# A change to a kernel

A Trainium2 kernel in Tile for eight cores. Each change is traced through the code before it is run; then its result is given, and at the end why.

## The inputs

From the reference program:

~~~python
D_MODEL = 2048
BATCH = 1
SEQ = 512
DEPTH = 1
POOL_WINDOWS = (2, 4, 8, 16)
POOL_GROUPS = 4
POOL_GROUP_DIM = D_MODEL // 16
POOL_WIDTH = POOL_GROUPS * POOL_GROUP_DIM
GDN_HEAD_DIM = 128
GDN_HEADS = (3 * D_MODEL // 8) // GDN_HEAD_DIM
GDN_WIDTH = GDN_HEADS * GDN_HEAD_DIM
GDN_CONV = 4
GDN_CHUNK = 64
LRU_BLOCK_DIM = 128
LRU_WIDTH = D_MODEL - POOL_WIDTH - GDN_WIDTH
LRU_BLOCKS = LRU_WIDTH // LRU_BLOCK_DIM
LRU_CONV = 4
LRU_C = 8.0
IN_SIZES = (POOL_WIDTH, GDN_WIDTH, GDN_WIDTH, GDN_WIDTH, GDN_WIDTH, GDN_HEADS, GDN_HEADS, LRU_WIDTH, LRU_WIDTH)
IN_COLS = POOL_WIDTH + 4 * GDN_WIDTH + 2 * GDN_HEADS + 2 * LRU_WIDTH
D_FF = 3 * D_MODEL
FFN_CONV = 3
EPS = 1e-6
kernel_name = 'hymba_pool_gdn_rglru_convffn'
~~~

The reference program's inputs, by name, type and shape, before any split over the cores:

~~~text
x: bfloat16 [1, 512, 2048]
norm1_w: bfloat16 [1, 2048]
w_in: bfloat16 [1, 2048, 5132]
pool_w: bfloat16 [1, 4, 128, 128]
pool_b: bfloat16 [1, 4, 128]
pool_scale: bfloat16 [1, 512]
gdn_conv_w: bfloat16 [1, 4, 2304]
gdn_a_log: bfloat16 [1, 6]
gdn_dt_bias: bfloat16 [1, 6]
gdn_norm_w: bfloat16 [1, 128]
lru_conv_w: bfloat16 [1, 4, 768]
lru_conv_b: bfloat16 [1, 768]
lru_wa: bfloat16 [1, 6, 128, 128]
lru_ba: bfloat16 [1, 768]
lru_wx: bfloat16 [1, 6, 128, 128]
lru_bx: bfloat16 [1, 768]
lru_lambda: bfloat16 [1, 768]
w_out: bfloat16 [1, 2048, 2048]
norm2_w: bfloat16 [1, 2048]
ffn_up: bfloat16 [1, 2048, 12288]
ffn_conv_w: bfloat16 [1, 3, 6144]
ffn_down: bfloat16 [1, 6144, 2048]
final_norm_w: bfloat16 [2048]
~~~

## The kernel

This version passes the check below. Parts that the changes do not touch are left out, as marked.

~~~python
import numpy as np
import ml_dtypes
from concourse import mybir
import concourse.bass as bass
from concourse.mybir import AluOpType as A, ActivationFunctionType as F
BF = mybir.dt.bfloat16
F32 = mybir.dt.float32
GROUPS = [list(range(8))]
ALL8 = ("core_a", "core_b", "hbm")
LEVELS = (1, 2, 4, 8, 16, 32, 64)
EPS = 1e-6
def input_shard_spec():
    return {
        "x": (None, ALL8, None),
        "w_out": (None, None, ALL8),
        "ffn_down": (None, ALL8, None),
        "ffn_conv_w": (None, None, ALL8),
    }
def const_tables():
    p = np.arange(128)[:, None]
    q = np.arange(128)[None, :]
    ident = (p == q)
    cb1 = np.stack([ident, p <= q], 1).astype(ml_dtypes.bfloat16)
    masks = []
    for b in LEVELS:
        masks.append(((p // b) % 2 == 0) & (q // b == p // b + 1))
    for b in LEVELS[:-1]:
        masks.append(((q // b) % 2 == 0) & (p // b == q // b + 1))
    cb2 = np.stack(masks, 1).astype(ml_dtypes.bfloat16)
    sel = np.zeros((128, 4, 64))
    for j in range(4):
        for k in range(128):
            sel[k, j, 4 * (k % 16) + j] = 1
    m16 = np.zeros((128, 64), np.float32)
    for a in range(64):
        for b in range(64):
            if a // 4 == b // 4:
                m16[a, b] = 1
    m8 = (p // 8 == q // 8).astype(np.float32)
    absel = np.zeros((12, 6, 2), np.float32)
    for h in range(6):
        absel[h, h, 0] = 1
        absel[6 + h, h, 1] = 1
    band = np.zeros((8, 128, 3, 256))
    for c in range(8):
        w, base, t0 = (2, 4, 8, 16)[c % 4], 192 * (c // 4), 256 * (c // 4)
        for t in range(t0, t0 + 256):
            for s in range(max(0, t - w + 1), t + 1):
                band[c, (s - base) % 128, (s - base) // 128, t - t0] += 1.0 / min(t + 1, w)
            band[c, (t - base) % 128, (t - base) // 128, t - t0] -= 1
    return dict(cb1=cb1, cb2=cb2, sel=sel.astype(ml_dtypes.bfloat16), m16=m16, m8=m8, absel=absel,
                band=band.astype(ml_dtypes.bfloat16))
def kernel(tc, ins, outs):
    nc = tc.nc
    out = outs[0][0]
    V, S, G, T = nc.vector, nc.scalar, nc.gpsimd, nc.tensor
    dma = nc.sync.dma_start
    tabs = {k: nc.inline_tensor(v, name="tab_" + k) for k, v in const_tables().items()}
    pid = nc.sync.partition_id()
    h6 = pid % 6
    p4 = pid % 4
    vpid = nc.vector.partition_id()
    vhalf = vpid // 4
    win = ins["w_in"][0].rearrange("(k p) f -> p k f", p=128)
    up = ins["ffn_up"][0].rearrange("(k p) f -> p k f", p=128)
    with (
        tc.sbuf_pool(name="keep", bufs=1) as keep,
        tc.psum_pool(name="ps", bufs=1) as pp,
        tc.manual_schedule(engines={mybir.EngineType.Activation, mybir.EngineType.SP, mybir.EngineType.PE, mybir.EngineType.DVE, mybir.EngineType.Pool}),
    ):
        cnt = [0]
        def bank(i, dtype=F32, shape=None):
            cnt[0] += 1
            if shape is None:
                shape = [128, 512] if dtype == F32 else [128, 1024]
            return pp.tile(shape, dtype, name="bk%d_%d" % (i, cnt[0]), tag="bank%d" % i)
        rot = [0]
        def mm(dtype=F32, shape=None, at=None):
            rot[0] = (rot[0] + 1) % 4 if at is None else at
            return bank(rot[0], dtype, shape)
        fixed = {"k": 1, "xr": 2, "q": 1, "v": 3, "gr": 2, "z": 2}
        cfixed = {"k": 3, "xr": 0, "q": 1, "v": 3}
        kt = lambda shape, dtype, name: keep.tile(shape, dtype, name=name, tag=name)
        cb1 = kt([128, 2, 128], BF, "cb1")
        ident, trib = cb1[:, 0, :], cb1[:, 1, :]
        ones = kt([128, 128], BF, "ones")[:]
        onesf = kt([128, 128], F32, "onesf")[:]
        sel = kt([128, 4, 64], BF, "sel")
        m16 = kt([64, 64], F32, "m16")
        absel = kt([12, 2], F32, "absel")
        eps_t = kt([128, 5], F32, "eps_t")
        prmA = kt([16, 128], BF, "prmA")
        prmB = kt([25, 128], BF, "prmB")
        n1r = kt([16, 128], BF, "n1r")
        n1 = kt([128, 16], F32, "n1")
        PA = kt([128, 16], F32, "PA")
        PT = kt([128, 25], F32, "PT")
        y2_all = kt([128, 16, 512], BF, "y2_all")
        yl_all = y2_all[:, 0:8]
        yp_all = y2_all[:, 8:12].rearrange("p a f -> p (a f)").rearrange("p (r t) -> p r t", r=8)
        n2r = kt([2, 128], BF, "n2r")
        yg_all = kt([128, 2, 8, 256], BF, "yg_all")
        x1_all = [kt([128, 2, 8, 256], BF, "x1_all0"), kt([128, 8, 512], BF, "x1_all1")]
        ss_all = kt([8, 512], F32, "ss_all")
        xr64 = kt([64, 8, 256], BF, "xr64")
        xo = kt([64, 8, 256], BF, "xo")
        wout = kt([128, 16, 256], BF, "wout")
        upw = [[kt([128, 16, 256], BF, "upw%d_%d" % (gv, i)) if i < 1 else None for i in range(3)] for gv in range(2)]
        x1T = kt([128, 2, 512], BF, "x1T")
        early_cm = tc.sbuf_pool(name="early", bufs=1, reuse_waits="tile")
        early = early_cm.__enter__()
        shared = {"xt": "P0", "dua": "P0", "la": "P0", "ssr": "P0", "dla": "P1",
                  "m2": "P1", "sq": "P2", "tr": "P2", "nth": "P3", "wab": "P3",
                  "lnm": "P4", "lno": "P4", "lnt_k": "P4", "bi": "P5", "x1q": "P5", "yp": "tq",
                  "w_k": "W0", "w_gr": "W0", "w_xr": "W1", "w_z": "W1", "w_q": "W2", "w_pool": "W2",
                  "uT": "rk_k", "u": "sqt_k", "dT": "tv", "kkb": "dg2", "osq": "LB8", "th": "s_k", "tz": "skb", "tk": "kbT", "hh": "ti",
                  "qd": "raw_k", "sqt_q": "hTm0", "yg0": "UB32", "pob": "LB16", "yl": "LB32", "egI": "hTm1", "ro": "UB2", "gz": "UB4", "ogt": "UB8", "x1s0": "LB1", "x1s1": "LB2", "ggr": "UB16", "mh": "LB4"}
        et = lambda shape, dtype, name: early.tile(shape, dtype, name=name, tag=shared.get(name, name))
        xt = et([128, 1024], BF, "xt")
        wab = et([128, 16, 12], BF, "wab")
        wb = {n: et([128, 16, 128], BF, "w_" + n) for n in ("q", "k", "v", "xr")}
        cb2 = et([128, 13, 128], BF, "cb2")
        band = et([128, 3, 256], BF, "band")
        poolw = et([128, 128], BF, "poolw")
        wawx = et([128, 2, 128], BF, "wawx")
        alog = et([128, 2], BF, "alog")
        hTm = [et([128, 4, 2, 64], BF, "hTm%d" % i) for i in range(2)]
        hT = [et([128, 8, 8, 64], BF, "hT%d" % i) for i in range(2)]
        ab_all = et([12, 8, 64], F32, "ab_all")
        rs = et([128, 8, 64], F32, "rs")
        xin = ins["x"][0]
        for h in range(2):
            dma(out=xt[64 * h:64 * h + 64, :], in_=xin[:, 1024 * h:1024 * h + 1024])
        S.dma_start(out=cb1[:], in_=tabs["cb1"][:, :, :])
        S.dma_start(out=n1r[:], in_=ins["norm1_w"][0].rearrange("(k p) -> k p", p=128))
        S.preload_act_table_set("natural_log_exp_and_others")
        c0 = 128 * h6
        dma(out=wab[:], in_=win[:, :, 3584:3596])
        dma(out=wb["k"][:], in_=win[:, :, bass.ds(1280 + 128 * h6, 128)])
        dma(out=prmA[0:12, :], in_=ins["gdn_conv_w"][0].rearrange("t (j h c) -> t j h c", j=3, c=128)[:, :, bass.ds(h6, 1), :].rearrange("t j a c -> (t j a) c"))
        dma(out=prmA[12:16, :], in_=ins["lru_conv_w"][0][:, bass.ds(c0, 128)])
        dma(out=absel[:], in_=tabs["absel"][:, bass.ds(h6, 1), :].rearrange("p a b -> p (a b)"))
        dma(out=alog[:, 0:1], in_=ins["gdn_a_log"][0:1, bass.ds(h6, 1)].partition_broadcast(128).rearrange("p a b -> p (a b)"))
        dma(out=alog[:, 1:2], in_=ins["gdn_dt_bias"][0:1, bass.ds(h6, 1)].partition_broadcast(128).rearrange("p a b -> p (a b)"))
        def load_up(gv, i, t):
            dma(out=t[:], in_=up[:, :, bass.ds(6144 * gv + 256 * i + 768 * pid, 256)])
        def load_w(name, src):
            wb[name] = et([128, 16, 128], BF, "w_" + name)
            dma(out=wb[name][:], in_=src)
        G.memset(onesf, 1.0)
        G.memset(ones, 1.0)
        V.memset(eps_t[:, 4:5], 4 * EPS)
        V.memset(eps_t[:, 0:1], EPS)
        V.memset(eps_t[:, 1:2], 1.0)
        V.memset(eps_t[:, 2:3], float(np.log(0.25)))
        V.memset(eps_t[:, 3:4], 512 * EPS * EPS)
        eps1, one1, lnquart, epsq, eps4 = (eps_t[:, i:i + 1] for i in range(5))
        cc_cm = tc.collective(
            replica_groups=GROUPS,
            shared_outs=[hT[0][:], hT[1][:], rs[:], ab_all[:], xo[:], yl_all, yp_all, yg_all[:], x1_all[0][:], x1_all[1][:], ss_all[:]],
            sems=13)
        cc = cc_cm.__enter__()
        sems = iter(cc.sems)
        def bcast(dst, src, **kw):
            s = next(sems)
            inc = cc.remote_dma_broadcast_einops(dst, src, remote_sem=s, **kw)
            cc.wait_inc(s, inc, acquire=[dst])
        sq = et([128, 1024], BF, "sq")
        ssx = et([128, 1], F32, "ssx")
        fold = et([128, 64], F32, "fold")
        fss = et([128, 64], F32, "fss")
        lrs = et([128, 64], F32, "lrs")
        rso = et([128, 64], F32, "rso")
        S.activation(sq[:], xt[:], F.Square, accum_out=ssx[:])
        V.tensor_tensor(fold[:], ident[:, 0:64], ident[:, 64:128], A.add)
        pst = [bank(6, BF), bank(4, BF)]
        pn = bank(5, BF)
        for b in range(8):
            T.transpose(pst[b // 4][:, 128 * (b % 4):128 * (b % 4) + 128], xt[:, 128 * b:128 * b + 128], ident)
            if b == 3:
                T.transpose(pn[:, 0:16], n1r[:], ident[0:16, 0:16])
        V.tensor_copy(n1[:], pn[:, 0:16])
        n1v = n1[:].rearrange("p (h b) -> p b h", h=2)
        for i in range(2):
            V.tensor_tensor(hTm[i][:], pst[i][:, 0:512].rearrange("p (b h r) -> p b h r", b=4, h=2),
                            n1v[:, 4 * i:4 * i + 4, :].unsqueeze(3).to_broadcast([128, 4, 2, 64]), A.mult)
        for i in range(2):
            bcast(hT[i][:], hTm[i][:].rearrange("p b h r -> p (b h) r"), repeat="R p k f -> S p R k f")
        pwarm = bank(3)
        def warm(n):
            for _ in range(n):
                T.matmul(pwarm[:], lhsT=ident, rhs=xt[:, 0:512], start=True, stop=True)
        warm(3)
        V.tensor_scalar(fss[:], fold[:], ssx[:], None, A.mult)
        pss0 = bank(5)
        T.matmul(pss0[:, 0:64], lhsT=onesf, rhs=fss[:], start=True, stop=True)
        S.activation(lrs[:], pss0[:, 0:64], F.Ln, scale=1.0 / 2048, bias=eps1)
        S.activation(rso[:], lrs[:], F.Exp, scale=-0.5)
        bcast(rs[:], rso[:], repeat="R p f -> S p R f")
        psab = bank(7)
        for k in range(16):
            T.matmul(psab[0:12, 0:64], lhsT=wab[:, k, :], rhs=hTm[(k % 8) // 4][:, k % 4, k // 8, :], start=(k == 0), stop=(k == 15))
        warm(9)
        abm = et([12, 64], F32, "abm")
        V.tensor_tensor(abm[:], psab[0:12, 0:64], rso[0:12, :], A.mult)
        bcast(ab_all[:], abm[:], repeat="R p f -> S p R f")
        rsf = rs[:].rearrange("p r f -> p (r f)")
        for r, nm in ((1, "lru_conv_b"), (2, "lru_ba"), (3, "lru_bx"), (4, "lru_lambda")):
            dma(out=prmB[r:r + 1, :], in_=ins[nm][0:1, bass.ds(c0, 128)])
        dma(out=prmB[0:1, :], in_=ins["gdn_norm_w"][0:1, :])
        dma(out=prmB[5:6, :], in_=ins["pool_b"][0][bass.ds(p4, 1), :])
        dma(out=prmB[6:7, :], in_=ins["pool_scale"][0:1, bass.ds(128 * p4, 128)])
        dma(out=prmB[7:25, :], in_=ins["ffn_conv_w"][0].rearrange("t (m c) -> (t m) c", c=128))
        V.tensor_copy(wb["xr"][0:1, 0, 0:1], abm[0:1, 0:1])
        dma(out=wb["xr"][:], in_=win[:, :, bass.ds(3596 + 128 * h6, 128)])
        dma(out=cb2[:], in_=tabs["cb2"][:, :, :])
        dma(out=wb["q"][:], in_=win[:, :, bass.ds(512 + 128 * h6, 128)])
        dma(out=wb["v"][:], in_=win[:, :, bass.ds(2048 + 128 * h6, 128)])
        dma(out=wawx[:, 0, :], in_=ins["lru_wa"][0][bass.ds(h6, 1)].rearrange("a p c -> (a p) c"))
        dma(out=wawx[:, 1, :], in_=ins["lru_wx"][0][bass.ds(h6, 1)].rearrange("a p c -> (a p) c"))
        pprm = bank(5, BF)
        T.transpose(pprm[:, 0:16], prmA[:], ident[0:16, 0:16])
        V.tensor_copy(PA[:], pprm[:, 0:16])
        dg = et([128, 16, 128], BF, "dg")
        for j in (1, 0, 2):
            for t in range(4):
                V.tensor_scalar(dg[:, 4 * j + t, :], ident, PA[:, 3 * t + j:3 * t + j + 1], None, A.mult)
        for t in range(4):
            V.tensor_scalar(dg[:, 12 + t, :], ident, PA[:, 12 + t:13 + t], None, A.mult)
        col = lambda i: PT[:, i:i + 1]
        raw = {}
        for n in ("k", "q", "v", "xr"):
            raw[n] = et([128, 515], BF, "raw_" + n)
            G.memset(raw[n][:, 0:3], 0.0)
        pj = {}
        korder = [k for i in range(2) for k in range(16) if (k % 8) // 4 == i]
        def proj_part(n, a, b):
            if a == 0:
                pj[n] = mm(at=fixed.get(n))
            for i in range(a, b):
                k = korder[i]
                T.matmul(pj[n][:], lhsT=wb[n][:, k, :], rhs=hT[(k % 8) // 4][:, :, (k % 4) * 2 + k // 8, :], start=(i == 0), stop=(i == 15))
        def evac_raw(n):
            dst = raw[n][:, 3:515] if n in ("k", "q", "v", "xr") else raw[n][:]
            V.tensor_tensor(dst, pj[n][:], rsf, A.mult)
        pcv_ = {}
        def conv4(name, j):
            p = mm(at=cfixed[name])
            for t in range(4):
                T.matmul(p[:], lhsT=dg[:, 4 * j + t, :], rhs=raw[name][:, t:t + 512], start=(t == 0), stop=(t == 3))
            pcv_[name] = p
        units = []
        def xr_done():
            load_w("z", win[:, :, bass.ds(2816 + 128 * h6, 128)])
            dma(out=xr64[:], in_=xin.rearrange("r (s f) -> r s f", s=8))
        rsw = et([128, 5, 64], F32, "rsw")
        hTw = [et([128, 5, 8, 64], BF, "hTw%d" % i) for i in range(2)]
        def q_done():
            for i in range(2):
                if i == 0:
                    dma(out=rsw[:], in_=rs[:, bass.ds(3 * (pid // 4), 5), :])
                dma(out=hTw[i][:], in_=hT[i][:, bass.ds(3 * (pid // 4), 5), :, :])
            load_w("pool", win[:, :, bass.ds(128 * p4, 128)])
            dma(out=band[:], in_=tabs["band"][bass.ds(pid, 1)].rearrange("a p b c -> (a p) b c"))
            dma(out=poolw[:], in_=ins["pool_w"][0][bass.ds(p4, 1)].rearrange("a p c -> (a p) c"))
            dma(out=wout[:], in_=ins["w_out"][0].rearrange("(k p) f -> p k f", p=128))
            dma(out=n2r[:], in_=ins["norm2_w"][0].rearrange("(k p) -> k p", p=128)[bass.ds(2 * pid, 2), :])
            dma(out=sel[:], in_=tabs["sel"][:, :, :])
            dma(out=m16[:], in_=tabs["m16"][0:64, :])
            for gv in range(2):
                load_up(gv, 0, upw[gv][0])
        xc = et([128, 512], BF, "xc")
        gr = et([128, 512], BF, "gr")
        gw = et([128, 512], F32, "gw")
        zz = et([128, 512], BF, "zz")
        raw["gr"], raw["z"] = gr, zz
        uT = et([128, 320], BF, "uT")
        pg2 = {}
        def gates():
            for i, n in enumerate(("r", "i")):
                pg2[n] = mm(at=2 if n == "r" else 0)
                T.matmul(pg2[n][:], lhsT=wawx[:, i, :], rhs=xc[:], start=True, stop=True)
        def pool_part(a, b):
            if a == 0:
                pj["pool"] = mm(at=1)
            for i in range(a, b):
                k = korder[i]
                T.matmul(pj["pool"][:, 0:320], lhsT=wb["pool"][:, k, :], rhs=hTw[(k % 8) // 4][:, :, (k % 4) * 2 + k // 8, :],
                         start=(i == 0), stop=(i == 15))
        def conv_part(name, j, a, b):
            if a == 0:
                pcv_[name] = mm(at=cfixed[name])
            for t in range(a, b):
                T.matmul(pcv_[name][:], lhsT=dg[:, 4 * j + t, :], rhs=raw[name][:, t:t + 512], start=(t == 0), stop=(t == 3))
        U2 = lambda n, i, done=None: lambda: (proj_part(n, 2 * i, 2 * i + 2), done() if done and i == 7 else None)
        U8 = lambda n, done=None: [U2(n, i, done) for i in range(8)]
        C2 = lambda n, j: [lambda: conv_part(n, j, 0, 2), lambda: conv_part(n, j, 2, 4)]
        vv_, gg_, zz_ = U8("v"), U8("gr"), U8("z")
        cv_ = C2("v", 2)
        units += U8("xr", xr_done) + U8("q", q_done) + vv_[:2] + C2("xr", 3) + vv_[2:4] + [gates] + C2("q", 0) + vv_[4:] + gg_[:3]
        units += cv_ + gg_[3:] + [lambda a=a: pool_part(a, a + 2) for a in range(0, 16, 2)] + zz_
        ui = [0]
        def fill(n):
            for _ in range(n):
                units[ui[0]]()
                ui[0] += 1
        proj_part("k", 0, 12)
        gs = et([128, 20, 4], F32, "gs")
        gb = et([128, 3, 4], BF, "gb")
        gcol = lambda i: gs[:, i, :]
        pab = bank(4)
        abf = ab_all[:].rearrange("p r f -> p (r f)")
        pabv = pab[:, 0:8].rearrange("p (n c) -> p n c", c=2)
        proj_part("k", 12, 16)
        for n in range(4):
            T.matmul(pabv[:, n, :], lhsT=abf[:, 128 * n:128 * n + 128], rhs=absel[:], start=True, stop=True)
        fill(2)
        load_w("gr", win[:, :, bass.ds(4364 + 128 * h6, 128)])
        al = et([128, 4], F32, "al")
        XA, XN, AB, E1, L1, SPL, GG, GC, GL, NB, EB, BE, EG, KBS, KDS, EGL, VBS, GH = range(18)
        V.tensor_copy(al[:, 0:2], alog[:])
        S.activation(al[:, 2:3], al[:, 0:1], F.Exp)
        V.tensor_scalar(gcol(XA), pabv[:, :, 0], al[:, 1:2], None, A.add)
        V.tensor_scalar(gcol(NB), pabv[:, :, 1], -1.0, 80.0, A.mult, A.min)
        V.tensor_scalar(gcol(XN), gcol(XA), -1.0, None, A.mult)
        V.tensor_tensor(gcol(AB), gcol(XA), gcol(XN), A.max)
        V.tensor_scalar(al[:, 3:4], al[:, 2:3], -1.0, None, A.mult)
        evac_raw("k")
        S.activation(gcol(E1), gcol(AB), F.Exp, scale=-1.0)
        S.activation(gcol(EB), gcol(NB), F.Exp)
        S.activation(gcol(L1), gcol(E1), F.Ln, bias=one1)
        S.preload_act_table_set("exp_and_others")
        V.scalar_tensor_tensor(gcol(SPL), gcol(XA), 0.0, gcol(L1), A.max, A.add)
        V.tensor_scalar(gcol(GG), gcol(SPL), al[:, 3:4], None, A.mult)
        V.tensor_copy(gb[:, 0, :], gcol(GG))
        V.tensor_copy(gcol(GH), gb[:, 0, :])
        V.tensor_tensor(gb[:, 1, :], gcol(GG), gcol(GH), A.subtract)
        V.tensor_scalar(gcol(EB), gcol(EB), 1.0, None, A.add)
        V.reciprocal(gcol(BE), gcol(EB))
        V.tensor_copy(gb[:, 2, :], gcol(BE))
        conv4("k", 1)
        pg = bank(5)
        for i in range(2):
            T.matmul(pg[:, 0:4], lhsT=trib, rhs=gb[:, i, :], start=(i == 0), stop=(i == 1))
        for i in range(2):
            T.matmul(pg[:, 4:8], lhsT=ones, rhs=gb[:, i, :], start=(i == 0), stop=(i == 1))
        pgr = bank(6)
        for n in range(4):
            for i in range(2):
                T.matmul(pgr[:, 128 * n:128 * n + 128], lhsT=gb[:, i, n:n + 1].to_broadcast([128, 128]), rhs=trib, start=(i == 0), stop=(i == 1))
        pbr = bank(7)
        for n in range(4):
            T.matmul(pbr[:, 128 * n:128 * n + 128], lhsT=gb[:, 2, n:n + 1].to_broadcast([128, 128]), rhs=ident, start=True, stop=True)
        V.tensor_copy(gs[:, GC:GC + 2, :], pg[:, 0:8].rearrange("p (a b) -> p a b", a=2))
        fill(1)
        tk = et([128, 512], BF, "tk")
        sk = et([128, 512], BF, "s_k")
        S.activation(tk[:], pcv_["k"][:], F.Tanh, scale=0.5)
        S.preload_act_table_set("natural_log_exp_and_others")
        V.scalar_tensor_tensor(sk[:], tk[:], 1.0, pcv_["k"][:], A.add, A.mult)
        def l2norm_a(n, src, bk):
            sqt = et([128, 512], BF, "sqt_" + n)
            V.tensor_tensor(sqt[:], src[:], src[:], A.mult)
            pss = bank(bk)
            T.matmul(pss[:], lhsT=ones, rhs=sqt[:], start=True, stop=True)
            return pss
        pssk = l2norm_a("k", sk, 4)
        dua = et([128, 4, 128], F32, "dua")
        dla = et([128, 4, 128], F32, "dla")
        skb = et([128, 512], BF, "skb")
        for n in range(4):
            V.tensor_scalar(dla[:, n, :], pgr[:, 128 * n:128 * n + 128], gs[:, GC, n:n + 1], 0.0, A.subtract, A.max)
        relu_u = lambda n: S.activation(dua[:, n, :], pgr[:, 128 * n:128 * n + 128], F.Relu, scale=-1.0, bias=gs[:, GC, n:n + 1])
        V.tensor_tensor(skb[:], sk[:], pbr[:], A.mult)
        fill(2)
        pprm2 = mm(BF, at=0)
        T.transpose(pprm2[:, 0:25], prmB[:], ident[0:25, 0:25])
        V.tensor_copy(PT[:], pprm2[:, 0:25])
        V.tensor_tensor(gcol(KDS), gcol(GL), gcol(GC), A.subtract)
        lp = et([128, 8], F32, "lp")
        hb = et([128, 4], F32, "hb")
        V.tensor_scalar(lp[:, 0:1], col(4), -1.0, None, A.mult)
        V.tensor_tensor(lp[:, 1:2], lp[:, 0:1], col(4), A.max)
        V.tensor_scalar(hb[:, 0:2], PT[:, 2:4], 0.5, None, A.mult)
        V.tensor_scalar(hb[:, 2:3], PT[:, 0:1], 0.5, None, A.mult)
        V.tensor_tensor(hb[:, 3:4], PT[:, 5:6], PT[:, 6:7], A.mult)
        DU = et([128, 4, 128], BF, "DU")
        DL = et([128, 4, 128], BF, "DL")
        DUi = et([128, 4, 128], BF, "DUi")
        eGr = et([128, 512], BF, "eGr")
        bc4 = lambda m: m.unsqueeze(1).to_broadcast([128, 4, 128])
        lnt = et([128, 512], F32, "lnt_k")
        rk = et([128, 512], BF, "rk_k")
        fill(4)
        S.activation(lnt[:], pssk[:], F.Ln, bias=eps4)
        S.activation(rk[:], lnt[:], F.Exp, scale=-0.5)
        kT = et([128, 512], BF, "n_k")
        kbT = et([128, 512], BF, "kbT")
        V.tensor_tensor(kT[:], sk[:], rk[:], A.mult)
        V.tensor_tensor(kbT[:], skb[:], rk[:], A.mult)
        S.activation(DL[:], dla[:], F.Exp, scale=-1.0)
        for n in range(4):
            relu_u(n)
        S.activation(DU[:], dua[:], F.Exp, scale=-1.0)
        pkkL, pkkU = bank(5), bank(4)
        for n in range(4):
            c = slice(128 * n, 128 * n + 128)
            T.matmul(pkkL[:, c], lhsT=kbT[:, c], rhs=kT[:, c], start=True, stop=True)
        for n in range(4):
            c = slice(128 * n, 128 * n + 128)
            T.matmul(pkkU[:, c], lhsT=kT[:, c], rhs=kbT[:, c], start=True, stop=True)
        kkb = et([128, 4, 128], BF, "kkb")
        S.activation(kkb[:], pkkU[:].rearrange("p (n t) -> p n t", n=4), F.Copy)
        pkt = bank(7, BF)
        for n in range(4):
            c = slice(128 * n, 128 * n + 128)
            T.transpose(pkt[:, c], kT[:, c], ident)
        UB, LB = {}, {}
        for b in LEVELS[:-1]:
            UB[b] = et([128, 4, 128], BF, "UB%d" % b)
            LB[b] = et([128, 4, 128], BF, "LB%d" % b)
        U = et([128, 4, 128], BF, "U")
        L = et([128, 4, 128], BF, "L")
        R = et([128, 4, 128], BF, "R")
        Rt = et([128, 4, 128], BF, "Rt")
        LB[64] = L
        def lblock(e, b):
            e.tensor_tensor(LB[b][:], L[:], bc4(cb2[:, 7 + LEVELS.index(b), :]), A.mult)
        def ublock(e, b):
            e.tensor_tensor(UB[b][:], U[:], bc4(cb2[:, LEVELS.index(b), :]), A.mult)
        V.tensor_tensor(L[:], pkkL[:].rearrange("p (n t) -> p n t", n=4), DL[:], A.mult)
        lblock(V, 1)
        V.tensor_tensor(Rt[:], bc4(ident), LB[1][:], A.subtract)
        V.tensor_tensor(U[:], kkb[:], DU[:], A.mult)
        ublock(V, 1)
        V.tensor_tensor(R[:], bc4(ident), UB[1][:], A.subtract)
        for b in (2, 4, 8, 16, 32):
            lblock(G, b)
            ublock(G, b)
        G.memset(L[0:64, :, :], 0.0)
        G.memset(L[64:128, :, 64:128], 0.0)
        ktok = et([128, 4, 128], BF, "ktok")
        S.activation(ktok[:], pkt[:, 0:512].rearrange("p (n t) -> p n t", n=4), F.Copy)
        S.activation(lp[:, 2:3], lp[:, 1:2], F.Exp, scale=-1.0)
        S.activation(lp[:, 3:4], lp[:, 2:3], F.Ln, bias=one1)
        S.activation(eGr[:], pgr[:], F.Exp)
        S.activation(gcol(EG), gcol(GC), F.Exp)
        S.activation(gcol(KDS), gcol(KDS), F.Exp)
        S.activation(gcol(EGL), gcol(GL), F.Exp)
        S.preload_act_table_set("exp_and_others")
        V.tensor_tensor(gcol(KBS), gcol(BE), gcol(EG), A.mult)
        V.tensor_scalar(gcol(VBS), gcol(BE), 0.5, None, A.mult)
        V.scalar_tensor_tensor(lp[:, 4:5], lp[:, 0:1], 0.0, lp[:, 3:4], A.max, A.add)
        V.tensor_scalar(lp[:, 5:6], lp[:, 4:5], -4.0, None, A.mult)
        V.tensor_scalar(lp[:, 6:7], lp[:, 4:5], 4.0, None, A.mult)
        kv = et([128, 4, 256], BF, "kv")
        kd = et([128, 4, 128], BF, "kd")
        egI = et([128, 4, 128], BF, "egI")
        pb3 = lambda i: gs[:, i, :].unsqueeze(2).to_broadcast([128, 4, 128])
        fill(7)
        def inv_level(b, f1, f2, a1=None, d1=None, mid=None, d2=None):
            last = b == 64
            rows = R[:].rearrange("p n (j two b) -> p n j two b", two=2, b=b)
            rowst = Rt[:].rearrange("p n (j two b) -> p n j two b", two=2, b=b)
            py = bank(4, F32)
            pyv = py[:, 0:256].rearrange("p (n j b) -> p n j b", n=4, b=b)
            for n in range(4):
                T.matmul(pyv[:, n], lhsT=LB[b][:, n, :], rhs=rows[:, n, :, 1, :], start=True, stop=True)
            y = et([128, 4, 64], BF, "y%d" % (LEVELS.index(b) % 2))
            S.activation(y[:].rearrange("p n f -> p (n f)"), py[:, 0:256], F.Copy)
            if not last:
                pz = bank(5, F32)
                pzv = pz[:, 0:256].rearrange("p (n j b) -> p n j b", n=4, b=b)
                for n in range(4):
                    T.matmul(pzv[:, n], lhsT=UB[b][:, n, :], rhs=rowst[:, n, :, 0, :], start=True, stop=True)
                z = et([128, 4, 64], BF, "z%d" % (LEVELS.index(b) % 2))
                V.tensor_copy(z[:].rearrange("p n f -> p (n f)"), pz[:, 0:256])
            fill(f1)
            if a1:
                a1()
            if d1:
                d1()
            p1 = bank(6, F32)
            for n in range(4):
                T.matmul(p1[:, 64 * n:64 * n + 64], lhsT=Rt[:, n, :], rhs=y[:, n, :], start=True, stop=True)
            if not last:
                p2 = bank(7, F32)
                for n in range(4):
                    T.matmul(p2[:, 64 * n:64 * n + 64], lhsT=R[:, n, :], rhs=z[:, n, :], start=True, stop=True)
            V.tensor_tensor(rows[:, :, :, 1, :], rows[:, :, :, 1, :],
                            p1[:, 0:256].rearrange("p (n j b) -> p n j b", n=4, b=b), A.subtract)
            if not last:
                V.tensor_tensor(rowst[:, :, :, 0, :], rowst[:, :, :, 0, :],
                                p2[:, 0:256].rearrange("p (n j b) -> p n j b", n=4, b=b), A.subtract)
            if mid:
                mid()
            fill(f2)
            if d2:
                d2()
        tq, q2, tv, v2 = (et([128, 512], BF, n) for n in ("tq", "q2", "tv", "v2"))
        tr = et([128, 512], F32, "tr")
        ti = et([128, 512], BF, "ti")
        nth = et([128, 512], F32, "nth")
        la = et([128, 512], F32, "la")
        m2 = et([128, 512], F32, "m2")
        ixc = et([128, 512], BF, "ixc")
        qd = et([128, 512], BF, "qd")
        sqq = et([128, 512], BF, "sqt_q")
        att = et([128, 4, 128], BF, "att")
        mh = et([128, 512], BF, "mh")
        lnm = et([128, 512], F32, "lnm")
        bi = et([128, 512], F32, "bi")
        hh = et([128, 512], BF, "hh")
        th = et([128, 512], BF, "th")
        tz = et([128, 512], BF, "tz")
        st = {}
        def l2_a1():
            S.activation(xc[:], pcv_["xr"][:], F.Identity, bias=col(1))
        def l4_a1():
            S.activation(tr[:], pg2["r"][:], F.Tanh, scale=0.5, bias=hb[:, 0:1])
            S.activation(ti[:], pg2["i"][:], F.Tanh, scale=0.5, bias=hb[:, 1:2])
        def l4_d2():
            V.scalar_tensor_tensor(ixc[:], ti[:], 1.0, xc[:], A.add, A.mult)
            S.activation(tq[:], pcv_["q"][:], F.Tanh, scale=0.5)
        def l8_a1():
            S.activation(la[:], tr[:], F.Exp, scale=lp[:, 5:6], bias=lp[:, 5:6])
            S.activation(nth[:], tr[:], F.Tanh, scale=lp[:, 6:7], bias=lp[:, 6:7])
            G.tensor_tensor(m2[:], la[:], la[:], A.mult)
            G.tensor_tensor(m2[:], m2[:], nth[:], A.mult)
            G.tensor_tensor(m2[:], m2[:], nth[:], A.add)
            G.tensor_scalar(m2[:], m2[:], 1e-18, None, A.max)
        def l8_d1():
            V.scalar_tensor_tensor(q2[:], tq[:], 1.0, pcv_["q"][:], A.add, A.mult)
        def l16_a1():
            S.activation(sqq[:], q2[:], F.Square, scale=0.128)
            S.activation(tv[:], pcv_["v"][:], F.Tanh, scale=0.5)
            S.preload_act_table_set("natural_log_exp_and_others")
        def l16_d1():
            V.tensor_tensor(qd[:], q2[:], eGr[:], A.mult)
            V.tensor_tensor(DUi[:], DU[:], bc4(trib), A.mult)
            G.tensor_tensor(kv[:, :, 0:128], ktok[:], pb3(KBS), A.mult)
            bcast(xo[:], xr64[:], rearrange="R p S f -> S p R f")
        def l16_mid():
            st["pat"] = mm(at=0)
            for n in range(4):
                c = slice(128 * n, 128 * n + 128)
                T.matmul(st["pat"][:, c], lhsT=kT[:, c], rhs=q2[:, c], start=True, stop=True)
        def l16_d2():
            V.tensor_tensor(att[:], st["pat"][:].rearrange("p (n t) -> p n t", n=4), DUi[:], A.mult)
            V.scalar_tensor_tensor(v2[:], tv[:], 1.0, pcv_["v"][:], A.add, A.mult)
        def l32_a1():
            st["pvt"] = pvt = mm(BF, at=3)
            for n in range(4):
                c = slice(128 * n, 128 * n + 128)
                T.transpose(pvt[:, c], v2[:, c], ident)
            S.activation(lnm[:], m2[:], F.Ln)
            S.activation(mh[:], lnm[:], F.Exp, scale=0.5, bias=lnquart)
            S.preload_act_table_set("exp_and_others")
        def l32_d1():
            evac_raw("gr")
            V.tensor_tensor(kv[:, :, 128:256], st["pvt"][:, 0:512].rearrange("p (n t) -> p n t", n=4), pb3(VBS), A.mult)
            G.memset(mh[:, 0:1], 0.25)
            G.tensor_tensor(bi[:], mh[:], ixc[:], A.mult)
            G.tensor_tensor(kd[:], ktok[:], pb3(KDS), A.mult)
        cg = float(np.sqrt(2.0 / np.pi))
        def l32_d2():
            S.activation(gw[:], gr[:], F.Square, scale=float(np.sqrt(0.044715 * cg)))
        def l64_a1():
            for n in range(1, 3):
                S.activation(egI[:, n, :], ident, F.Copy, scale=gs[:, EGL, n:n + 1])
        def l64_d1():
            V.tensor_tensor_scan(hh[:], la[:], bi[:], 0.0, A.mult, A.add)
        yl = et([128, 512], BF, "yl")
        gr, zz = raw["gr"], raw["z"]
        inv_level(2, 2, 2, None, lambda: evac_raw("xr"), None, l2_a1)
        inv_level(4, 3, 3, l4_a1, lambda: evac_raw("q"), None, l4_d2)
        inv_level(8, 3, 3, l8_a1, l8_d1, None, lambda: evac_raw("v"))
        inv_level(16, 3, 3, l16_a1, l16_d1, l16_mid, l16_d2)
        inv_level(32, 3, 3, l32_a1, l32_d1, None, l32_d2)
        inv_level(64, 3, 3, l64_a1, l64_d1)
        V.scalar_tensor_tensor(gw[:], gw[:], cg, gr[:], A.add, A.mult)
        S.activation(th[:], gw[:], F.Tanh)
        V.tensor_tensor(uT[:], pj["pool"][:, 0:320], rsw[:].rearrange("p r f -> p (r f)"), A.mult)
        pw = [bank(4), bank(5)]
        wcu = et([128, 4, 256], BF, "wcu")
        for n in range(4):
            T.matmul(pw[n // 2][:, 256 * (n % 2):256 * (n % 2) + 256], lhsT=R[:, n, :], rhs=kv[:, n, :], start=True, stop=True)
        S.activation(wcu[:, 0:2, :], pw[0][:].rearrange("p (n t) -> p n t", n=2), F.Copy)
        V.scalar_tensor_tensor(gr[:], th[:], 1.0, gr[:], A.add, A.mult)
        V.tensor_copy(wcu[:, 2:4, :], pw[1][:].rearrange("p (n t) -> p n t", n=2))
# ... lines 591 to 596 left out
        AT = et([128, 2, 128], BF, "AT")
        for n in (1, 2):
            T.matmul(pA[:, 128 * n - 128:128 * n], lhsT=wc(n), rhs=kd[:, n, :], start=True, stop=True)
        V.tensor_tensor(AT[:], egI[:, 1:3, :], pA[:, 0:256].rearrange("p (n t) -> p n t", n=2), A.subtract)
        st_ps = [bank(7), bank(4), bank(7)]
        SS = et([128, 3, 128], BF, "SS")
        def state(n):
            T.matmul(st_ps[n][:, 0:128], lhsT=kd[:, n, :], rhs=uc(n), start=True, stop=(n == 0))
            if n:
                T.matmul(st_ps[n][:, 0:128], lhsT=AT[:, n - 1, :], rhs=SS[:, n - 1, :], start=False, stop=True)
            V.tensor_copy(SS[:, n, :], st_ps[n][:, 0:128])
# ... lines 608 to 620 left out
        Qe = et([128, 3, 128], BF, "Qe")
        V.tensor_tensor(Qe[:], qd[:, 128:512].rearrange("p (n t) -> p n t", n=3), pQ[:, 0:384].rearrange("p (n t) -> p n t", n=3), A.subtract)
        fill(2)
        state(2)
        evac_raw("z")
        pd = mm(at=3)
        for n in range(3):
# ... lines 628 to 645 left out
        yp = et([128, 256], BF, "yp")
        V.tensor_scalar(yp[:], py_[:, 0:256], col(5), col(6), A.add, A.mult)
        bcast(yp_all, yp[:], repeat="R p f -> S p R f")
        po1 = [bank(4), bank(7)]
        pieces = [(0, 0, 256), (0, 256, 256), (1, 0, 512)]
        def out_res(p):
            m, t0, tn = pieces[p]
            for r in range(tn // 64):
                T.matmul(po1[p][:, 64 * r:64 * r + 64], lhsT=xo[:, t0 // 64 + r, 128 * m:128 * m + 128], rhs=ident[0:64, 0:64], start=(r == 0), stop=False)
        def out_add(p, base, n, src, stop=False):
            m, t0, tn = pieces[p]
            for j in range(n):
                T.matmul(po1[p][:, 0:tn], lhsT=wout[:, base + j, 128 * m:128 * m + 128], rhs=src(j, t0, tn), start=False, stop=(stop and j == n - 1))
# ... lines 659 to 671 left out
        og = et([128, 512], BF, "ogt")
        V.scalar_tensor_tensor(og[:], pob[:], hb[:, 2:3], zz[:], A.mult, A.mult)
        yg = [et([128, 256], BF, "yg%d" % h) for h in range(2)]
        for h in range(2):
# ... lines 676 to 706 left out
        def up_mm(f, gv, m, h=None):
            for r in range(8):
                w = upw[gv][f // 2][:, 2 * r + m, 128 * (f % 2):128 * (f % 2) + 128]
                if m == 1:
                    T.matmul(pf[f, gv][:], lhsT=w, rhs=x1_all[1][:, r, :], start=False, stop=(r == 7))
                elif h is None:
                    T.matmul(pf[f, gv][:].rearrange("p (h t) -> p h t", h=2), lhsT=w, rhs=x1_all[0][:, :, r, :], start=(r == 0), stop=False)
                else:
                    T.matmul(pf[f, gv][:, 256 * h:256 * h + 256], lhsT=w, rhs=x1_all[0][:, h, r, :], start=(h == 0 and r == 0), stop=False)
# ... lines 716 to 732 left out
        lt = lambda shape, dtype, name: late.tile(shape, dtype, name=name, tag=name)
# ... lines 734 to 751 left out
        dma(out=down[:], in_=ins["ffn_down"][0].rearrange("(k p) f -> p k f", p=128))
        dma(out=m8[:], in_=tabs["m8"][:, :])
        for i in range(16):
            dma(out=fnw8[8 * i:8 * i + 8, :], in_=ins["final_norm_w"].rearrange("(c f) -> c f", c=8))
            dma(out=fnw[4 * i:4 * i + 4, :], in_=ins["final_norm_w"].rearrange("(j f) -> j f", j=4))
        act = [lt([128, 512], BF, "act%d" % f) for f in range(6)]
        for f in range(6):
# ... lines 759 to 763 left out
            if f == 2:
# ... lines 765 to 775 left out
                V.tensor_copy(x1r[:].rearrange("p i c -> p (i c)"), px[:])
                V.tensor_copy(x1pad[:, bass.ds(vpid * 256, 256)], x1r[:, 3, :])
            todo = [(g, v, m, h) for m, h in ((1, None),) for g in range(2) for v in range(2)] if f == 1 else [(f, v, m, None) for v in range(2) for m in range(2)]
            for t in todo:
                up_mm(*t)
        for f in range(6):
# ... lines 782 to 784 left out
            V.tensor_tensor(gp[:, 2:514], pgv[0][:], r2[:], A.mult)
            w3 = lambda t: col(7 + 6 * t + f)
            cv = lt([128, 512], BF, "cv%d" % (f % 2))
            V.tensor_scalar(cv[:], gp[:, 2:514], w3(2), None, A.mult)
# ... lines 789 to 797 left out
        with tc.collective(replica_groups=GROUPS, shared_outs=e3v + [e3[3]] + [t[:] for t in e4 + e4h], sems=12) as cc:
# ... lines 799 to 825 left out
            def send(t):
                part = parts[t]
                own = part[:, bass.ds(vpid * 256, 256)]
                V.tensor_tensor(own, own, x1r[:, t, :], A.add)
                s = next(sems)
                inc = cc.remote_dma_broadcast_einops(e3v[t], part[:].rearrange("p (c f) -> p c f", c=8), remote_sem=s, rearrange="R (S i) c f -> S (i c) R f")
                cc.wait_inc(s, inc, acquire=[e3v[t]])
            def mid_a(t):
                a1 = lt([128, 4, 256], F32, "a1")
                fs = lt([128, 4], F32, "gs%d" % t)
                V.tensor_tensor(a1[:], e3v[t][:, 0:4], e3v[t][:, 4:8], A.add)
                V.tensor_tensor(a1[:, 0:2], a1[:, 0:2], a1[:, 2:4], A.add)
                V.tensor_tensor(a1[:, 0], a1[:, 0], a1[:, 1], A.add)
                S.activation(a1[:, 2], a1[:, 0], F.Square, accum_out=fs[:, 0:1])
                fins[t] = (a1, fs)
# ... lines 841 to 853 left out
            def final_a(t):
                pf = fins[t] = bank(4 + 2 * (t % 2))
                for j in range(4):
                    T.matmul(pf[0:64, :], lhsT=sel[:, j, :], rhs=e3[t][:, 512 * j:512 * j + 512], start=(j == 0), stop=(j == 3))
                fs = lt([64, 4], F32, "fs%d" % t)
                fsq = lt([64, 512], BF, "fsq%d" % (t % 2))
                S.activation(fsq[:], pf[0:64, :], F.Square, accum_out=fs[:, 0:1])
                fins[t] = (pf, fs)
# ... lines 862 to 891 left out
~~~

## The check

Each version is built for the chip and then run in the instruction-level simulator with its race detector on. The run must end, and the outputs must be finite and agree with the reference within bounds. A version can fail by a data race, a semaphore race, a deadlock, NaN or inf, wrong values, a read of memory that it has not written, or a refusal by the build. The simulator fills memory that was never written with NaN and refuses most reads of bytes that still belong to an earlier tile. Tile gives a tile its slot at its first write; tiles of one tag take their slots in the order in which the code first writes them, while other ready work may be reordered; a deadlock over slots is found when the kernel is built. The race detector takes semaphore waits and drains, with what follows from them, as order. Queue order serves between TensorE's matmuls and transposes, except in the row-tile case below; on another engine it does not order a compute instruction's write after an earlier compute instruction's read, whatever the distance. It also counts as data races, when nothing orders them, two engines on one PSUM bank and 32-partition quadrant, reads included; two matmuls from different row tiles of one tiling mode into one bank and quadrant; and two Pool instructions in which different Q7 cores both read or both write the same 16 partitions, the cores being counted from each operand's start partition. A wait on an engine's compute instruction covers its earlier compute instructions. Most reads of SBUF or PSUM bytes last written under another tensor's name are refused, padding included.

## Change 1, to the kernel above

~~~diff
--- before.py
+++ after.py
@@ -186,11 +186,11 @@
                             n1v[:, 4 * i:4 * i + 4, :].unsqueeze(3).to_broadcast([128, 4, 2, 64]), A.mult)
         for i in range(2):
             bcast(hT[i][:], hTm[i][:].rearrange("p b h r -> p (b h) r"), repeat="R p k f -> S p R k f")
-        pwarm = bank(3)
         def warm(n):
+            pwarm = bank(0)
             for _ in range(n):
                 T.matmul(pwarm[:], lhsT=ident, rhs=xt[:, 0:512], start=True, stop=True)
-        warm(3)
+        warm(4)
         V.tensor_scalar(fss[:], fold[:], ssx[:], None, A.mult)
         pss0 = bank(5)
         T.matmul(pss0[:, 0:64], lhsT=onesf, rhs=fss[:], start=True, stop=True)
@@ -205,16 +205,16 @@
         V.tensor_tensor(abm[:], psab[0:12, 0:64], rso[0:12, :], A.mult)
         bcast(ab_all[:], abm[:], repeat="R p f -> S p R f")
         rsf = rs[:].rearrange("p r f -> p (r f)")
+        V.tensor_copy(wb["xr"][0:1, 0, 0:1], abm[0:1, 0:1])
+        dma(out=wb["xr"][:], in_=win[:, :, bass.ds(3596 + 128 * h6, 128)])
+        dma(out=cb2[:], in_=tabs["cb2"][:, :, :])
+        dma(out=wb["q"][:], in_=win[:, :, bass.ds(512 + 128 * h6, 128)])
         for r, nm in ((1, "lru_conv_b"), (2, "lru_ba"), (3, "lru_bx"), (4, "lru_lambda")):
             dma(out=prmB[r:r + 1, :], in_=ins[nm][0:1, bass.ds(c0, 128)])
         dma(out=prmB[0:1, :], in_=ins["gdn_norm_w"][0:1, :])
         dma(out=prmB[5:6, :], in_=ins["pool_b"][0][bass.ds(p4, 1), :])
         dma(out=prmB[6:7, :], in_=ins["pool_scale"][0:1, bass.ds(128 * p4, 128)])
         dma(out=prmB[7:25, :], in_=ins["ffn_conv_w"][0].rearrange("t (m c) -> (t m) c", c=128))
-        V.tensor_copy(wb["xr"][0:1, 0, 0:1], abm[0:1, 0:1])
-        dma(out=wb["xr"][:], in_=win[:, :, bass.ds(3596 + 128 * h6, 128)])
-        dma(out=cb2[:], in_=tabs["cb2"][:, :, :])
-        dma(out=wb["q"][:], in_=win[:, :, bass.ds(512 + 128 * h6, 128)])
         dma(out=wb["v"][:], in_=win[:, :, bass.ds(2048 + 128 * h6, 128)])
         dma(out=wawx[:, 0, :], in_=ins["lru_wa"][0][bass.ds(h6, 1)].rearrange("a p c -> (a p) c"))
         dma(out=wawx[:, 1, :], in_=ins["lru_wx"][0][bass.ds(h6, 1)].rearrange("a p c -> (a p) c"))
@@ -314,7 +314,11 @@
         proj_part("k", 12, 16)
         for n in range(4):
             T.matmul(pabv[:, n, :], lhsT=abf[:, 128 * n:128 * n + 128], rhs=absel[:], start=True, stop=True)
+        evac_raw("k")
+        warm(3)
+        conv4("k", 1)
         fill(2)
+        warm(2)
         load_w("gr", win[:, :, bass.ds(4364 + 128 * h6, 128)])
         al = et([128, 4], F32, "al")
         XA, XN, AB, E1, L1, SPL, GG, GC, GL, NB, EB, BE, EG, KBS, KDS, EGL, VBS, GH = range(18)
@@ -325,7 +329,6 @@
         V.tensor_scalar(gcol(XN), gcol(XA), -1.0, None, A.mult)
         V.tensor_tensor(gcol(AB), gcol(XA), gcol(XN), A.max)
         V.tensor_scalar(al[:, 3:4], al[:, 2:3], -1.0, None, A.mult)
-        evac_raw("k")
         S.activation(gcol(E1), gcol(AB), F.Exp, scale=-1.0)
         S.activation(gcol(EB), gcol(NB), F.Exp)
         S.activation(gcol(L1), gcol(E1), F.Ln, bias=one1)
@@ -338,7 +341,6 @@
         V.tensor_scalar(gcol(EB), gcol(EB), 1.0, None, A.add)
         V.reciprocal(gcol(BE), gcol(EB))
         V.tensor_copy(gb[:, 2, :], gcol(BE))
-        conv4("k", 1)
         pg = bank(5)
         for i in range(2):
             T.matmul(pg[:, 0:4], lhsT=trib, rhs=gb[:, i, :], start=(i == 0), stop=(i == 1))
@@ -364,6 +366,7 @@
             pss = bank(bk)
             T.matmul(pss[:], lhsT=ones, rhs=sqt[:], start=True, stop=True)
             return pss
+        warm(2)
         pssk = l2norm_a("k", sk, 4)
         dua = et([128, 4, 128], F32, "dua")
         dla = et([128, 4, 128], F32, "dla")
@@ -375,15 +378,6 @@
         fill(2)
         pprm2 = mm(BF, at=0)
         T.transpose(pprm2[:, 0:25], prmB[:], ident[0:25, 0:25])
-        V.tensor_copy(PT[:], pprm2[:, 0:25])
-        V.tensor_tensor(gcol(KDS), gcol(GL), gcol(GC), A.subtract)
-        lp = et([128, 8], F32, "lp")
-        hb = et([128, 4], F32, "hb")
-        V.tensor_scalar(lp[:, 0:1], col(4), -1.0, None, A.mult)
-        V.tensor_tensor(lp[:, 1:2], lp[:, 0:1], col(4), A.max)
-        V.tensor_scalar(hb[:, 0:2], PT[:, 2:4], 0.5, None, A.mult)
-        V.tensor_scalar(hb[:, 2:3], PT[:, 0:1], 0.5, None, A.mult)
-        V.tensor_tensor(hb[:, 3:4], PT[:, 5:6], PT[:, 6:7], A.mult)
         DU = et([128, 4, 128], BF, "DU")
         DL = et([128, 4, 128], BF, "DL")
         DUi = et([128, 4, 128], BF, "DUi")
@@ -402,6 +396,15 @@
         for n in range(4):
             relu_u(n)
         S.activation(DU[:], dua[:], F.Exp, scale=-1.0)
+        V.tensor_copy(PT[:], pprm2[:, 0:25])
+        V.tensor_tensor(gcol(KDS), gcol(GL), gcol(GC), A.subtract)
+        lp = et([128, 8], F32, "lp")
+        hb = et([128, 4], F32, "hb")
+        V.tensor_scalar(lp[:, 0:1], col(4), -1.0, None, A.mult)
+        V.tensor_tensor(lp[:, 1:2], lp[:, 0:1], col(4), A.max)
+        V.tensor_scalar(hb[:, 0:2], PT[:, 2:4], 0.5, None, A.mult)
+        V.tensor_scalar(hb[:, 2:3], PT[:, 0:1], 0.5, None, A.mult)
+        V.tensor_tensor(hb[:, 3:4], PT[:, 5:6], PT[:, 6:7], A.mult)
         pkkL, pkkU = bank(5), bank(4)
         for n in range(4):
             c = slice(128 * n, 128 * n + 128)
~~~

### Trace

1. Hunks in order.
 - (a) `pwarm = bank(3)` becomes `pwarm = bank(0)` inside `warm`, so each call makes a new tile of tag bank0; the first call goes from 3 matmuls to 4.
 - (b) The `wb["xr"]` marker copy and the xr, cb2 and q loads move ahead of the `prmB` loads on the SP queue.
 - (c) `evac_raw("k")`, `warm(3)` and `conv4("k", 1)` now stand before `fill(2)`, with `warm(2)` after it. This touches banks 1, 3, 0 and 2.
 - (d), (e) The old `evac_raw("k")` and `conv4("k", 1)` go.
 - (f) `warm(2)` is added before `pssk` (bank 0, `xt`).
 - (g), (h) The PT copy, KDS, `lp` and `hb` move from after the `pprm2` transpose to after the DU exponential.

2. Does a late warm read `xt` after its slot has gone? Tag P0 holds `xt`, `dua`, `la` and `ssr`. The last warm is (f), written before `dua = et(...)`. The first write of `dua` is `relu_u(0)`, later still, after `fill(4)` and the DL exponential. That write must wait for the warm matmuls, which wait for nothing ACT does afterwards. Columns 0:512 of `xt` were filled by the two 64-partition loads. P0 closes at `relu_u(n)`.

3. Bank 0, run by hand: warm(4), warm(9), warm(3), warm(2), warm(2), then `pprm2 = mm(BF, at=0)`. All writers so far are TensorE, full 128-row matmuls with `start=True`, and no warm tile is read. The row tile is the same throughout, so queue order serves. `pprm2` is written by its own transpose in columns 0:25, and exactly those are read by `V.tensor_copy(PT[:], pprm2[:, 0:25])`. By the Trainium skill's PSUM page a 2-byte transpose writes pairs and overwrites; the odd last slot is padded at column 25, which is not read.

4. Is bank 0 wanted again before the delayed PT copy releases it? Units used by then: fill 2+1+2+4 = 9, namely xr 0..7 (bank 2) and q 0 (bank 1). The next bank-0 tile is `conv_part("xr", ...)`, after 8 + 8 + 2 = 18 units. `fill(7)` reaches 16, and level 2's first `fill(2)` uses the two v units. Its second `fill(2)` opens the conv, well after the PT copy on V. There is no slot cycle and no PE write into bank 0 beside the DVE read.

5. Conv k. It reads `raw["k"][:, t:t + 512]`: columns 0:3 from the Pool memset, 3:515 from `evac_raw("k")`, now just above it. `dg[:, 4..7]` come from the first turn of `for j in (1, 0, 2)`. `pj["k"]` is complete after `proj_part("k", 12, 16)`. Bank 3 has had no earlier user now that pwarm has left; next is v (unit 16), after `tk` and `sk` have read `pcv_["k"]`. Conv's four-matmul accumulation is not broken, since warm uses another bank.

6. Could the move of evac stop the queues? V: abm, marker, PA copy, dg, evac, al, XA. Evac waits for proj k and `rs`; the al chain waits for pab. PE: proj k, pab, warm(3), conv (waits for evac), fill(2). Pab waits for `ab_all`, whose sends depend on abm, earlier on every core; `rs` comes from `rso`, earlier again. No wait points back at conv.

7. Bank 1 goes from k to q. Q unit 0 is unit 8, inside `fill(4)`, after `evac_raw("k")` has drained bank 1; that tile release orders it.

8. SP order. Do the `prmB` rows still arrive for the transpose? Rows 0, 1–4, 5, 6 and 7:25 make 25, all loaded; `T.transpose(pprm2[:, 0:25], prmB[:], ...)` consumes the tile. Ahead of them the xr load waits for the marker copy, which waits for abm. The marker is still the first write to W1; `w_z` follows in `xr_done`. Loads on one queue complete in no stated order, but each has its own destination and readers.

9. Delayed values: does anything read PT, hb, lp or KDS in the gap? The gap holds fill(4), lnt, rk, kT, kbT, DL, relu_u and DU. The relu bias is `gs[:, GC, ...]`, not KDS. Units 5..8 run xr and q projections plus `xr_done`, which uses no PT. `lp[:, 2:3]` and the KDS exponential come later, after ktok; `col(1)` is in `l2_a1`. V's KDS subtract writes a gs column apart from GC, which ACT only reads.

10. PE writes pkkL and pkkU (banks 5, 4) while V works through PT and hb; V reads bank 0 then, so no bank is shared. `L` reads pkkL after them in V's order.

11. down_mm, final_b and mid_b are partly left out, but no touched tile reaches them. The riskiest new access is the late warm read of `xt` in P0, closed by `dua` being first written in `relu_u` afterwards. No fault was found, so the forecast is a pass.

Verdict before the run: it passes the check (chance of passing: 92 in 100).

### Result

The version passed the check.

## Why change 1 passed

A near version deadlocked:

~~~text
concourse.bass_interp.DeadlockException: Deadlock detected!
Tile w_z_414 (needed by I-415, InstDMACopy from kernel.py::149) is waiting for a slot of tag 'W1' of pool 'early' (bufs=1); all of that tag's slots are held by w_xr_139.
Tile bk3_10_321 (needed by I-322, InstMatmult from kernel.py::250) is waiting for a slot of tag 'bank3' of pool 'ps' (bufs=1); all of that tag's slots are held by bk3_4_200.
If the tiles on a line above must be live at the same time, raise bufs= for their tag or give some of them another tag.
Core 0, ins I-323, InstMatmult from kernel.py::250 deadlocked waiting for instruction I-322, InstMatmult from kernel.py::250 to start in instruction I-323
[cut]
~~~

From that version to this one:

~~~diff
--- before.py
+++ after.py
@@ -187,6 +187,6 @@
         for i in range(2):
             bcast(hT[i][:], hTm[i][:].rearrange("p b h r -> p (b h) r"), repeat="R p k f -> S p R k f")
-        pwarm = bank(3)
         def warm(n):
+            pwarm = bank(0)
             for _ in range(n):
                 T.matmul(pwarm[:], lhsT=ident, rhs=xt[:, 0:512], start=True, stop=True)
~~~

The change adds warm-up matmuls on both sides of `conv4("k", 1)`, whose output is bank 3 (`cfixed["k"]` is 3). That is where it could most easily have broken. `pwarm = bank(0)` inside `warm` keeps it right. No warm tile holds bank 3, so conv k is its first user.

In the near version, one tile made by `pwarm = bank(3)` serves every call. Counting `bank` calls, it is the fourth, `bk3_4`, and conv k is the tenth, `bk3_10`, the two tiles the message names. The last calls, `warm(2)` after `fill(2)` and `warm(2)` before `pssk`, stand after the conv in the PE order. A tile keeps its slot until its last accessor finishes. I-322 therefore waits for `bk3_4_200`, whose last matmuls stand behind it in the same queue. I-323 waits for I-322 to start. The W1 line is likely a consequence: the xr projection that would free `w_xr` also stands behind the conv.

In the kernel before the change, `pwarm` was in bank 3 too, but `warm(9)`, its last use, came before the conv. In bank 0 the next other user, `pprm2`, comes after the last warm, and conv xr after the PT copy. The rule, slot release after the last access against queue order, comes from the message and the code.

On a chip. No chip run of this version is shown, and a pass in the simulator leaves that open.

The trace in hindsight. The forecast was right. Steps 3, 4 and 5 decided it: the list of bank 0 writers, the count of 9 units used against 18 before conv xr, and "Bank 3 has had no earlier user now that pwarm has left". These recount correctly, as do the 25 `prmB` rows and unit 8 for q 0. Step 11 ranks the late read of `xt` in P0 as riskiest; the near version's run shows that the slot of the warm tile was the tighter place, which step 5 closed in one clause without following what a bank 3 tile would do. The pass settles for the checker the doubts about P0, the delayed PT copy and the reordered loads. Steps 3, 4 and 5 rest on printed lines. Step 11 names `down_mm`, `final_b` and `mid_b`, none of which is printed, so its statement that no touched tile reaches them cannot be checked here.

To carry over. When a change adds late uses of a tile that was made early, find its last use in the engine's order and check that no other tile of the same `bufs=1` tag is first written before it.
